# A change to a kernel

A Trainium2 kernel in raw Bass. Each change is traced through the code before it is run; then its result is given, and at the end why.

## The inputs

From the reference program:

~~~python
D_MODEL = 2048
BATCH = 1
SEQ = 256
DEPTH = 1
DEC_BATCH = 8
DEC_SEQ = 1
PAST_LEN = 2048
PAGE_SIZE = 128
CONV_WIDTH = D_MODEL // 2
RET_WIDTH = D_MODEL - CONV_WIDTH
RET_HEADS = 8
RET_HEAD_DIM = RET_WIDTH // RET_HEADS
CONV_K = 3
RET_CHUNK = 128
ROPE_BASE = 10000.0
IN_WIDTH = 3 * CONV_WIDTH + 4 * RET_WIDTH
PEER_HEADS = 8
PEER_NKEYS = 128
PEER_N = PEER_NKEYS * PEER_NKEYS
PEER_QDIM = 256
PEER_HALF = PEER_QDIM // 2
PEER_TOPK = 16
PEER_TOKEN_BLOCK = 128
EPS = 1e-6
GN_EPS = 1e-5
kernel_name = "hymba_conv_retention_peer_step"
_drawn_inputs = setup_inputs
def setup_inputs(seed: int = 0) -> dict:
    key = jax.random.key(seed)
    ks = jax.random.split(key, 16)
    f32 = jnp.float32
    nrm = lambda k, s, sc: jax.random.normal(k, s, f32) * sc
    return {
        'x_prompt': nrm(ks[0], (BATCH, SEQ, D_MODEL), 1.0),
        'x_sample': nrm(ks[1], (DEC_BATCH, DEC_SEQ, D_MODEL), 1.0),
        'state_conv': nrm(ks[2], (DEPTH, DEC_BATCH, CONV_K - 1, CONV_WIDTH), 1.0),
        'state_ret': nrm(ks[3], (DEPTH, DEC_BATCH, RET_HEADS, RET_HEAD_DIM, RET_HEAD_DIM), 1.0),
        'norm_mix_g': 1.0 + nrm(ks[4], (DEPTH, D_MODEL), 0.02),
        'w_in': nrm(ks[5], (DEPTH, D_MODEL, IN_WIDTH), D_MODEL ** -0.5),
        'conv_w': nrm(ks[6], (DEPTH, CONV_K, CONV_WIDTH), CONV_K ** -0.5),
        'ret_gn_g': 1.0 + nrm(ks[7], (DEPTH, RET_WIDTH), 0.02),
        'ret_gn_b': nrm(ks[8], (DEPTH, RET_WIDTH), 0.02),
        'w_out': nrm(ks[9], (DEPTH, D_MODEL, D_MODEL), D_MODEL ** -0.5),
        'norm_ffn_g': 1.0 + nrm(ks[10], (DEPTH, D_MODEL), 0.02),
        'peer_w_q': nrm(ks[11], (DEPTH, D_MODEL, PEER_HEADS * PEER_QDIM), D_MODEL ** -0.5),
        'peer_sub_keys': nrm(ks[12], (DEPTH, PEER_HEADS, 2, PEER_NKEYS, PEER_HALF), PEER_HALF ** -0.5),
        'peer_u': nrm(ks[13], (DEPTH, PEER_N, D_MODEL), D_MODEL ** -0.5),
        'peer_v': nrm(ks[14], (DEPTH, PEER_N, D_MODEL), PEER_HEADS ** -0.5),
        'norm_final_g': 1.0 + nrm(ks[15], (D_MODEL,), 0.02),
    }
def setup_inputs(seed=0):
    import zlib
    import numpy as np
    out = dict(_drawn_inputs(seed))
    spreads = {}
    factors = {'ret_gn_g': 11.877, 'ret_gn_b': 12.096, 'norm_final_g': 20.664, 'norm_ffn_g': 12.939}
    for name, (base, spread) in spreads.items():
        noise = np.random.default_rng([zlib.crc32(name.encode()), seed]).standard_normal(out[name].shape)
        drawn = base * np.exp(spread * noise) if base else spread * noise
        out[name] = __import__('jax').numpy.asarray(drawn.astype(out[name].dtype))
    for name, factor in factors.items():
        out[name] = (out[name] * factor).astype(out[name].dtype)
    return out
~~~

## The kernel

This version passes the check below. Parts that the changes do not touch are left out, as marked.

~~~python
from contextlib import ExitStack, contextmanager
import numpy as np
import concourse.bass as bass
from concourse import mybir
F32 = mybir.dt.float32
F32R = mybir.dt.float32r
U32 = mybir.dt.uint32
BF16 = mybir.dt.bfloat16
ALU = mybir.AluOpType
ACT = mybir.ActivationFunctionType
AX = mybir.AxisListType
P = 128
D = 2048
NPROMPT, NSAMPLE = 256, 8
T = NPROMPT + NSAMPLE
# ... lines 16 to 19 left out
NK, TOPK = 128, 16
# ... lines 21 to 23 left out
HALF = 8
# ... lines 25 to 30 left out
GROUPS = NK // GROUP
SPAN = 64
GB = 8
BATCHES = T // GB
STAGED = 3
# ... lines 36 to 38 left out
PARTS = 3
LEAD = 7
# ... lines 41 to 61 left out
ROUTE_AT = 32
ROUTE = ((LEAD + 1) * GROUP - ROUTE_AT) * T
# ... lines 64 to 85 left out
TOK = ((0, 128), (128, 128), (256, 8))
# ... lines 87 to 133 left out
    def did(self, ins):
        ins.then_inc(self.sem, 1)
        self.k += 1
# ... lines 137 to 146 left out
def build(nc, halves, xT, conv_state, ret_state, norm_mix, conv_w, gn_g, gn_b, norm_ffn, keysT, norm_fin,
          consts, out_yT, out_conv, out_pret, out_sret):
    with ExitStack() as ctx:
# ... lines 150 to 155 left out
        wlo = sb("wlo", [P, RING, HALF, P], F32R)
        xhi = sb("xhi", [P, CH, T], F32R)
        xlo = sb("xlo", [P, CH, T], F32R)
        acc = sb("acc", [P, CH, T])
        keep = sb("keep", [P, KEEP])
        gains = sb("gains", [P, 3, CH])
        stats = sb("stats", [P, 3, T])
        meansq, rstd, newton = stats[:, 0], stats[:, 1], stats[:, 2]
        total = newton
        i1T = sb("i1T", [P, T, 2], BF16)
        i2T = sb("i2T", [P, T, 2], BF16)
        gate_parts = stats[:].rearrange("p a t -> p (a t)").bitcast(BF16)\
            .rearrange("p (n t d) -> p n t d", n=PARTS, d=2)
        iota16 = sb("iota16", [P, NK], BF16)
        pair = sb("pair", [P, 2, T])
        warm = sb("warm", [P, 4])
        r_tok = sb("r_tok", [P, 3])
        mix = ExitStack()
        xghi = sb("xghi", [P, CH, T], F32R, mix)
        xglo = sb("xglo", [P, CH, T], F32R, mix)
        tables = sb("tables", [P, NCONST - KEEP], F32, mix)
        vT = sb("vT", [P, T], F32, mix)
        kT = sb("kT", [P, T], F32, mix)
        qT = sb("qT", [P, T], F32, mix)
        swapped = sb("swapped", [P, 2, T], F32, mix)
        rot = sb("rot", [P, T], F32, mix)
        v_tok = sb("v_tok", [P, 2, P], F32, mix)
        k_tok = sb("k_tok", [P, 2, P], F32, mix)
        vs_all = sb("vs_all", [P, P, NSAMPLE], F32, mix)
        outer = sb("outer", [P, NSAMPLE, P], F32, mix)
        scored = sb("scored", [P, 2, P], F32, mix)
        qx = sb("qx", [P, P], F32, mix)
        state1 = sb("state1", [P, P], F32, mix)
        state2 = sb("state2", [P, P], F32, mix)
        s_old = sb("s_old", [P, NSAMPLE, P], F32, mix)
        s_new = sb("s_new", [P, NSAMPLE, P], F32, mix)
        s_parts = sb("s_parts", [P, PARTS, NSAMPLE, P], BF16, mix)
        s_rest = sb("s_rest", [P, NSAMPLE, P], F32, mix)
        q_parts = sb("q_parts", [P, NSAMPLE, PARTS], BF16, mix)
        q_rest = sb("q_rest", [P, NSAMPLE], F32, mix)
        oT = sb("oT", [P, T], F32, mix)
        dev = sb("dev", [P, T], F32, mix)
        gnorm = sb("gnorm", [P, T], F32, mix)
        silu = sb("silu", [P, T], F32, mix)
        gate_raw = sb("gate_raw", [P, T], F32, mix)
        gn = sb("gn", [P, 2, HEADS], F32, mix)
        cw = sb("cw", [P, HEADS, 3], F32, mix)
        hcs = sb("hcs", [P, T], F32, mix)
        up = sb("up", [P, 2 + NPROMPT], F32, mix)
        us = sb("us", [P, 3, NSAMPLE], F32, mix)
        sconv = sb("sconv", [P, HEADS, 2, NSAMPLE], F32, mix)
        conv_out = sb("conv_out", [P, HEADS, 2 + 2 * NSAMPLE], F32, mix)
        yv = sb("yv", [P, T], F32, mix)
        rx = sb("rx", [P, T], F32, mix)
        rx2 = sb("rx2", [P, T], F32, mix)
        squares = sb("squares", [P, SQ_RING, T], F32, mix)
        mix.close()
        hid = sb("hid", [P, (LEAD + 1) * GROUP, T])
        here = hid[:, LEAD_TILES:].rearrange("p a t -> p (a t)").rearrange("p (i b k t) -> p i b k t", i=2, b=BLOCKS, k=QUAD)
        scope = ExitStack()
        route_mem = sb("route_mem", [P, ROUTE], F32, scope)
        scope.close()
        wexp_hi = sb("wexp_hi", [P, GROUP, T], F32R)
        wexp_lo = sb("wexp_lo", [P, GROUP, T], F32R)
        onehot1 = sb("onehot1", [P, GB, SPAN], BF16)
        gated1 = sb("gated1", [P, 2, PARTS, GB, SPAN], BF16)
        onehot2 = sb("onehot2", [P, 2, GB, P], BF16)
        assert SPAN * STAGED * GB <= GROUP * T
        stages = [sb("stage", [P, SPAN, STAGED * GB])[:],
                  route_mem[:, 0:SPAN * STAGED * GB].rearrange("p (k t) -> p k t", k=SPAN)]
        values = nc.dram_tensor("values", (P, NSAMPLE), F32).ap()
        gates = nc.dram_tensor("gates", (2 * QUADS, P, BLOCKS, QUAD, STAGED * GB), F32).ap()
        def carver(region):
            at = [0]
            def carve(*shape):
                n = int(np.prod(shape))
                at[0] += n
                assert at[0] <= ROUTE
                names = " ".join("abcd"[:len(shape)])
                return region[:, at[0] - n:at[0]].rearrange(f"p ({names}) -> p {names}",
# ... lines 236 to 243 stand in the diff
        idx4 = carve(2, 4, TOPK).bitcast(U32)
        sval = carve(2, HEADS, 2, TOPK)
        sidx = carve(2, HEADS, 2, TOPK)
        cand1 = carve(2, NCAND)
        cand2 = carve(2, NCAND)
        pval = carve(2, TOPK)
        ppos = carve(2, TOPK).bitcast(U32)
        idle = carve(1)
        rows_sb = carve(2, TOPK)
        samp = carve(HEADS, 2, NK)
        packed = carve(2, NK)
        packed2 = carve(2, NK)
        pshift = carve(3, HEADS, TOPK)
        pexp = carve(3, HEADS, TOPK)
        carve = carver(route_mem[:])
        cand = carve(2, HEADS, NCAND)
        places = carve(2, HEADS, TOPK)
        rows16 = carve(TOPK).bitcast(BF16).rearrange("p (n a) -> p n a", n=2)
        marks = carve(SETS * TOPK * TOPK // 2).bitcast(BF16)
        marked = carve(SETS * TOPK * TOPK // 2).bitcast(BF16)
        twin = carve(SETS * TOPK).bitcast(BF16).rearrange("p (m d) -> p m d", d=2)
        row_of = carve(SETS, TOPK)
        keys1 = carve(SETS * TOPK // 2).bitcast(BF16)
        keys2 = carve(SETS * TOPK // 2).bitcast(BF16)
        pkval = carve(2, TOPK)
        pkidx = carve(2, TOPK).bitcast(U32)
        pkids = carve(2, 1, TOPK)
        pkcand = carve(NCAND)
        pkcand2 = carve(NCAND)
        pkpicks = carve(3, TOPK)
        pkbest = pkpicks[:, 0]
        pkpos = carve(TOPK).bitcast(U32)
        pkplaces = carve(1, TOPK)
        picks = carve(3, 3, HEADS, TOPK)
        pickv, pick1, pick2 = (picks[:, n] for n in range(3))
        pgate = carve(3, HEADS, TOPK)
        ptotal = carve(3, HEADS)
        precip = carve(3, HEADS)
        gate_rest = carve(1, T)
        bank = [ctx.enter_context(nc.psum_tensor(f"bank{b}", [P, 512], F32)) for b in range(8)]
        ones, ident, iota = (keep[:, CONSTS[n][0]:sum(CONSTS[n])] for n in ("ones", "ident", "iota"))
        def table(name):
            a, n = CONSTS[name]
            return tables[:, a - KEEP:a - KEEP + n]
        raw_full = [sem(f"raw_full{s}") for s in range(RING)]
        hi_done = sem("hi_done")
        lo_done = sem("lo_done")
        half_used = sem("half_used")
        bank_free = [sem(f"bank_free{b}") for b in range(BANKS)]
        keep_in = sem("keep_in")
        consts_in = sem("consts_in")
        gain_in = sem("gain_in")
        warm_set = sem("warm_set")
        xh_ready = sem("xh_ready")
        x2_ready = sem("x2_ready")
        x2h_ready = sem("x2h_ready")
        r_turned = sem("r_turned")
        r_tok_ready = sem("r_tok_ready")
        silu_done = sem("silu_done")
        x_in = [sem(f"x_in{c}") for c in range(4)]
        keys_in = sem("keys_in")
        sq_ready = sem("sq_ready")
        sq_used = sem("sq_used")
        sq_summed = sem("sq_summed")
        sum_done = sem("sum_done")
        ms_ready = sem("ms_ready")
        root_ready = sem("root_ready")
        norm_ready = sem("norm_ready")
        swap_ready = sem("swap_ready")
        rot_ready = sem("rot_ready")
        values_saved = sem("values_saved")
        values_in = sem("values_in")
        outer_ready = sem("outer_ready")
        state2_ready = sem("state2_ready")
        turned = sem("turned")
        tok_ready = sem("tok_ready")
        att_ready = sem("att_ready")
        st_done = sem("st_done")
        s1_ready = sem("s1_ready")
        snew_ready = sem("snew_ready")
# ... lines 324 to 341 left out
        q_ready = sem("q_ready")
# ... lines 343 to 398 left out
        def _(sp):
# ... lines 400 to 435 left out
            for b, (c, n) in enumerate(FINAL):
# ... lines 437 to 499 left out
        def _(act):
            def hi_half(r, off):
# ... lines 502 to 505 left out
                nc.scalar.copy(whi[:, s], raw[:, s]).then_inc(hi_done, 1)
# ... lines 507 to 524 left out
            def state_part(p, n):
                sem_, of, done = ((snew_ready, s_new, s_part1), (s_rest1, s_rest, s_part2))[n]
                for t in range(2):
                    act.wait_ge(sem_, 2 * p + t + 1)
                    some = slice(4 * t, 4 * t + 4)
                    nc.scalar.copy(s_parts[:, n, some], of[:, some]).then_inc(done, 1)
            def high_y(p):
                act.wait_ge(y_made, p + 1)
                nc.scalar.copy(xhi[:, bass.ds(p, 1), :], yv[:].unsqueeze(1)).then_inc(y_high, 1)
            def swap(k):
                nc.scalar.copy(swapped[0:64, k - 1], bank[k][64:128, 0:T])
                nc.scalar.copy(swapped[64:128, k - 1], bank[k][0:64, 0:T]).then_inc(swap_ready, 1)
# ... lines 537 to 565 left out
            def head(h):
# ... lines 567 to 572 left out
                if att:
                    act.wait_ge(turned, h)
                    nc.scalar.copy(v_tok[:], bank[4][:, 0:2 * P].rearrange("p (c e) -> p c e", c=2))
                    nc.scalar.activation(k_tok[:], bank[5][:, 0:2 * P].rearrange("p (c e) -> p c e", c=2),
                                         ACT.Identity, scale=of_head("zeta", h - 1)).then_inc(tok_ready, 1)
                if norm:
                    root(h)
                if loads_tiles(h) and not first:
                    hi_half(r, 4)
                if att:
                    state_part(h - 1, 0)
                if loads_tiles(h) and not first:
                    hi_half(r, 5)
                if att:
                    act.wait_ge(st_done, h)
                    nc.scalar.copy(state1[:], bank[7][:, 0:P]).then_inc(s1_ready, 1)
                    state_part(h - 1, 1)
                if tiles:
                    tile_done(r, 1)
                    if not first:
                        act.wait_ge(rot_ready, h * 2)
                    swap(1)
                if loads_tiles(h) and not first:
                    ahead(r, 2)
                if att:
                    act.wait_ge(o_done, h)
                    nc.scalar.copy(oT[:, 0:NPROMPT], bank[6][:, 0:NPROMPT]).then_inc(o_ready, 1)
                if tiles:
                    tile_done(r, 2)
                    swap(2)
                if loads_tiles(h) and not first:
                    ahead(r, 3)
                if norm and (not isinstance(h, int) or h <= HEADS):
                    high_y(h - 2)
                if att:
                    act.wait_ge(dev_ready, h)
                    nc.scalar.activation(gnorm[:], dev[:], ACT.Square).then_inc(dsq_ready, 1)
                    act.wait_ge(bank_free[3], h)
                    if not (isinstance(h, int) and h < 2):
                        act.wait_ge(y_made, h - 1)
                    nc.scalar.activation(silu[:], gate_raw[:], ACT.Silu).then_inc(silu_done, 1)
            for h in range(2):
                head(h)
            with act.Fori(2, HEADS) as h:
                head(h)
            head(HEADS)
            r0 = W_CONV // 2
            ahead(r0, BANKS)
            head(HEADS + 1)
            ahead(r0, BANKS + 1)
            high_y(HEADS - 1)
            load_root(1)
            for k in range(BANKS + 2, T_CONV):
                ahead(r0, k)
            r0 = W_OUT // 2
            for c in range(CH):
                ahead(r0, c)
                act.wait_ge(x1_ready, c + 1)
                squares_of(c, CH + c, acc[:, c, :])
                times_gains(1, c)
            samp_sets = samp.rearrange("p h c k -> p (h c) k")
            def scores_out(j, b):
                act.wait_ge(sc_done, j + 1)
                if not isinstance(j, int) or j >= 2:
                    act.wait_ge(top_done, j - 1)
                if isinstance(j, int) and j == 0:
                    act.wait_ge(r_tok_ready, 1)
                for t in range(2):
                    nc.scalar.activation(sc[:, b, t], bank[4 + b][:, t * NK:(t + 1) * NK], ACT.Identity,
                                         scale=r_tok[:, t:t + 1])
                nc.scalar.activation(samp_sets[0:NSAMPLE, bass.ds(j, 1)],
                                     bank[4 + b][0:NSAMPLE, 2 * NK:3 * NK].unsqueeze(1), ACT.Identity,
                                     scale=r_tok[0:NSAMPLE, 2:3]).then_inc(sc_ready, 1)
            r0 = W_Q // 2
            act.wait_ge(keys_in, 32)
            def query_tiles(i):
                for k in range(4):
                    ahead(r0 + i * 2, k)
                    first = isinstance(i, int) and i == 0
                    if first and k == 0:
                        root_of_sum(2)
# ... lines 654 to 660 stand in the diff
                    nc.scalar.copy(xhi[:, bass.ds(i * 4 + k, 1), :], pair[:, k % 2].unsqueeze(1)).then_inc(x2h_ready, 1)
            query_tiles(0)
            with act.Fori(1, SETS // 4) as i:
                query_tiles(i)
            scores_out(SETS - 1, (SETS - 1) % 2)
            def gelu_out(r, k, g):
                tile_done(r, k)
                b = k % BANKS
                nc.scalar.activation(hid[:, slot_of(g, k)], bank[b][:, 0:T].unsqueeze(1), ACT.Gelu)\
                    .then_inc(bank_free[b], 1)
            def stage_out(n):
                act.wait_ge(gb_used, n + 1)
                b, t0 = n // STAGED, n % STAGED * GB
                i = stage_of(b)
                if t0 == 0 and stored_of(b, i):
                    act.wait_ge(gates_stored[i], 16 * stored_of(b, i))
                nc.scalar.copy(stages[i][:, :, t0:t0 + GB], bank[4 + n % 2][:].rearrange("p (t a) -> p a t", t=GB))\
                    .then_inc(gb_out, 1)
            def fetch_gates(g, i):
                wait_gates(act, g // (GROUPS // 2))
                act.dma_start(here[:, i], gates[2 * g + i]).then_inc(gates_in[i], 16)
            for n in range(LEAD_TILES):
                r, k = C_LEAD // 2, n
                ahead(r, k)
                if n == EXP_AT:
                    act.wait_ge(gate_shift, 1)
                    nc.scalar.activation(pexp[:, 0:2], pshift[:, 0:2], ACT.Exp)
                    nc.scalar.activation(pexp[0:NSAMPLE, 2], pshift[0:NSAMPLE, 2], ACT.Exp).then_inc(gate_exp, 1)
                for m in LEAD_BATCHES.get(n - 1, ()):
                    stage_out(m)
                if n == ROUTE_AT:
                    act.wait_ge(picks_turned, 1)
                gelu_out(C_LEAD // 2 + n // GROUP * (GROUP // 2), n % GROUP, n // GROUP)
            for m in LEAD_BATCHES[LEAD_TILES - 1]:
                stage_out(m)
            def weigh_hi(g, j, freed, buf):
                for k in (2 * j, 2 * j + 1):
                    if k == 0:
                        act.wait_ge(half_used, freed)
                    act.wait_ge(gt_ready, g * GROUP + k + 1)
                    nc.scalar.copy(expanded(buf)[0][:, k:k + 1], hid[:, slot_of(g, k)]).then_inc(wh_ready, 1)
                if j % 2 and g + 1 < GROUPS:
                    fetch_gates(g + 1, j // 2)
            def rounds(g):
                r = C_MAIN // 2 + g * (TILES_ROUND // 2)
                for k in range(TILES_ROUND):
                    ahead(r, k)
                    for m in ROUND_BATCHES.get((g, k - 1), ()):
                        stage_out(m)
                    if k < QUAD:
                        weigh_hi(g, k, RING * r, None)
                    elif g == MIXED - 1 and GROUP <= k < GROUP + QUAD:
                        weigh_hi(g + 1, k - GROUP, RING * r + 2 * GROUP, 0)
                    if 0 < k <= GROUP:
                        act.wait_ge(w_ready, g * GROUP + k)
                        gelu_out(r, k - 1, g + LEAD)
            def v_round(g, buf):
                r = C_TAIL // 2 + (g - MIXED) * (GROUP // 2)
                for k in range(GROUP):
                    ahead(r, k)
                    if k < QUAD:
                        weigh_hi(g + 1, k, RING * r, 1 - buf)
            for g in range(MIXED):
                rounds(g)
            for g in range(MIXED, GROUPS - 1):
                v_round(g, (g - MIXED) % 2)
            load_root(2)
            r = C_TAIL // 2 + (GROUPS - 1 - MIXED) * (GROUP // 2)
            for c in range(CH):
                if c % 2 == 0 and c // 2 < GROUP - 1:
                    ahead(r, c // 2)
                act.wait_ge(bank_free[c % BANKS],
                            FREED_TAIL + (GROUPS - 1 - MIXED) * (CH // BANKS) + c // BANKS + 1)
                squares_of(c, 2 * CH + c, acc[:, c, :])
                nc.scalar.activation(acc[:, c, :], acc[:, c, :], ACT.Identity, scale=gains[:, 2, c:c + 1])\
                    .then_inc(y_scaled, 1)
            root_of_sum(3)
        @block.tensor
        def _(pe):
            def half(r, off, out, mh, ml, start, stop, waits=()):
                s = off % RING
                pe.wait_ge(lo_done, RING * r + off + 1)
                for c in range(HALF):
# ... lines 744 to 747 left out
                    mm = nc.tensor.matmul(out, wlo[:, s, c], mh[c], start=False, stop=stop and c == HALF - 1)
                mm.then_inc(half_used, 1)
# ... lines 750 to 762 left out
            def sum_over_partitions(n):
# ... lines 764 to 767 left out
                for i, part in enumerate(parts):
                    if n == 3 and i:
                        pe.wait_ge(sq_ready, 3 * CH)
                    mm = nc.tensor.matmul(bank[7][:, 0:T], ones, part, start=i == 0, stop=i == len(parts) - 1)
                mm.then_inc(sum_done, 1)
            def norm_waits(base):
                return tuple({c: [(norm_ready, base + (s * HALF + c) // 2 + 1)] for c in range(0, HALF, 2)}
                             for s in range(2))
            def turn(p):
                pe.wait_ge(bank_free[0], p + 1)
                pe.wait_ge(rot_ready, 2 * p + 2)
                for t in range(2):
                    nc.tensor.transpose(bank[4][:, t * P:(t + 1) * P], vT[:, t * P:(t + 1) * P], ident)
                for t in range(2):
                    nc.tensor.transpose(bank[5][:, t * P:(t + 1) * P], kT[:, t * P:(t + 1) * P], ident)
                for t in range(2):
                    mm = nc.tensor.matmul(bank[6][:, t * P:(t + 1) * P], kT[:, t * P:(t + 1) * P],
                                          qT[:, t * P:(t + 1) * P], start=True, stop=True)
                mm.then_inc(turned, 1)
            def states(p):
                if not (isinstance(p, int) and p == 0):
                    pe.wait_ge(ms_ready, p)
                pe.wait_ge(tok_ready, p + 1)
                pe.wait_ge(att_ready, p + 1)
                for t in range(2):
                    mm = nc.tensor.matmul(bank[7][:, t * P:(t + 1) * P], k_tok[:, t], v_tok[:, t],
                                          start=True, stop=True)
                mm.then_inc(st_done, 1)
            def outputs(p):
                pe.wait_ge(s1_ready, p + 1)
                nc.tensor.matmul(bank[6][:, 0:P], v_tok[:, 0], scored[:, 0], start=True, stop=True)
                nc.tensor.matmul(bank[6][:, P:2 * P], v_tok[:, 1], scored[:, 1], start=True, stop=False)
                nc.tensor.matmul(bank[6][:, P:2 * P], state1[:], qx[:], start=False, stop=True)
                pe.wait_ge(q_parts_ready, p + 1)
                pe.wait_ge(s_parts_ready, 2 * p + 2)
                for b in range(NSAMPLE):
                    at = NPROMPT + PARTS * b
                    for n in range(PARTS):
                        mm = nc.tensor.matmul(bank[6][:, at:at + PARTS], s_parts[:, n, b], q_parts[:, b],
                                              start=n == 0, stop=n == PARTS - 1)
                mm.then_inc(o_done, 1)
            def mean(p):
                pe.wait_ge(o_ready, p + 1)
                pe.wait_ge(os_ready, p + 1)
                nc.tensor.matmul(bank[7][:, 0:T], ones, oT[:], start=True, stop=True).then_inc(mean_done, 1)
            def variance(p):
                pe.wait_ge(dsq_ready, p + 1)
                nc.tensor.matmul(bank[7][:, 0:T], ones, gnorm[:], start=True, stop=True).then_inc(var_done, 1)
            def head(h):
                r, first = h * 2, isinstance(h, int) and h == 0
                tiles, att, _ = steps_of(h)
                for k, part in enumerate((turn, states, outputs, mean)):
                    if att:
                        part(h - 1)
                    if tiles:
                        tile(r, k, h, k, xghi, xglo, norm_waits(0) if first and k == 0 else ({}, {}),
                             (lambda: sum_over_partitions(1)) if first and k == 2 else None)
                    elif loads_tiles(h):
                        tile(W_CONV // 2, k, W_CONV // BANKS, k, xghi, xglo)
                if att:
                    variance(h - 1)
            for h in range(2):
                head(h)
            with pe.Fori(2, HEADS) as h:
                head(h)
            head(HEADS)
            for k in range(BANKS, T_CONV):
                tile(W_CONV // 2, k, W_CONV // BANKS, k, xghi, xglo)
            def out_tiles(i):
                first = isinstance(i, int) and i == 0
                for k in range(4):
                    w = ({}, {})
                    if first and k == 0:
                        w = tuple({c: [(y_ready, y_turn(s * HALF + c) + 1)] for c in range(HALF)} for s in range(2))
                    if not first:
                        pe.wait_ge(x1_ready, i * 4 + k - 3)
                    tile(W_OUT // 2 + i * 2, k, FREED_U0 if first else None, k, xhi, xlo, w)
            out_tiles(0)
            with pe.Fori(1, CH // 4) as i:
                out_tiles(i)
            def score(j, b):
# ... lines 849 to 856 stand in the diff
                first = isinstance(i, int) and i == 0
                for k in range(4):
                    w = norm_waits(CH // 2) if first and k == 0 else ({}, {})
                    if first:
                        pe.wait_ge(x1_ready, CH - BANKS + k + 1)
                    else:
                        pe.wait_ge(q_ready, i * 4 + k - 3)
                    b = bank[k][:, 0:T]
                    r = W_Q // 2 + i * 2
                    half(r, 2 * k, b, [xghi[:, c, :] for c in range(HALF)], [xglo[:, c, :] for c in range(HALF)],
                         True, False, w[0])
                    if first and k == 0:
                        sum_over_partitions(2)
                    else:
                        if first and k == 1:
                            pe.wait_ge(x2_ready, 1)
                            for t, (t0, n) in enumerate(TOK):
                                mm = nc.tensor.matmul(bank[7][0:n, t:t + 1], rstd[:, t0:t0 + n], ident[:, 0:1],
                                                      start=True, stop=True)
                            mm.then_inc(r_turned, 1)
                            pe.wait_ge(keys_in, 32)
                        score(i * 4 + k - 1, (k - 1) % 2)
                    half(r, 2 * k + 1, b, [xghi[:, HALF + c, :] for c in range(HALF)],
                         [xglo[:, HALF + c, :] for c in range(HALF)], False, True, w[1])
            query_tiles(0)
            with pe.Fori(1, SETS // 4) as i:
                query_tiles(i)
            score(SETS - 1, (SETS - 1) % 2)
            def batch(n, e):
                pe.wait_ge(gb_ready, n + 1)
                if not (isinstance(n, int) and n < 2):
                    pe.wait_ge(gb_out, n - 1)
                for t in range(GB):
                    o = bank[4 + e][:, t * SPAN:(t + 1) * SPAN]
                    for part in range(PARTS):
                        mm = nc.tensor.matmul(o, onehot2[:, e, t], gated1[:, e, part, t],
                                              start=part == 0, stop=part == PARTS - 1)
                mm.then_inc(gb_used, 1)
            for k in range(GROUP):
                if k < BANKS:
                    pe.wait_ge(q_ready, SETS - BANKS + k + 1)
                    b = bank[k][:, 0:T]
                    for s in range(2):
                        w = {c: [(norm_ready, CH + s * HALF + c + 1)] for c in range(HALF)} if k == 0 else {}
                        half(C_LEAD // 2, 2 * k + s, b, [xhi[:, s * HALF + c, :] for c in range(HALF)],
                             [xlo[:, s * HALF + c, :] for c in range(HALF)], s == 0, s == 1, w)
                else:
                    tile(C_LEAD // 2, k, FREED_U0, k, xhi, xlo)
            def lead_tile(g, k):
                tile(C_LEAD // 2 + g * (GROUP // 2), k, FREED_U0 + g * (GROUP // BANKS), k, xhi, xlo)
            with pe.Fori(1, TURN_AT // GROUP) as g:
                for k in range(GROUP):
                    lead_tile(g, k)
            for n in range(TURN_AT // GROUP * GROUP, TURN_AT):
                lead_tile(n // GROUP, n % GROUP)
            pe.wait_ge(picks_ready, 1)
            for b, src in ((4, pick1), (5, pick2), (6, pgate)):
                for t, (t0, n) in enumerate(TOK):
                    flat = src[:, t].rearrange("p h k -> p (h k)")
                    mm = nc.tensor.transpose(bank[b][:, t0:t0 + n], flat[0:n], ident[0:n, 0:n])
            mm.then_inc(picks_turned, 1)
            for n in range(TURN_AT, LEAD_TILES):
                lead_tile(n // GROUP, n % GROUP)
                for m in LEAD_BATCHES.get(n, ()):
                    batch(m, m % 2)
            def v_tiles(r, k0, o4, off0, g, buf, hook):
                w_hi, w_lo = expanded(buf)
                for k in range(GROUP):
                    for s in range(2):
                        off = off0 + 2 * k + s
                        out_free(o4, off)
                        w = {0: [(w_ready, (g + 1) * GROUP)]} if k == 0 and s == 0 else {}
                        half(r, 2 * (k0 + k) + s, bank[off % BANKS][:, 0:T], [w_hi[:, c] for c in range(GROUP)],
                             [w_lo[:, c] for c in range(GROUP)], True, True, w)
                    hook(k0 + k)
            def rounds(g):
                r = C_MAIN // 2 + g * (TILES_ROUND // 2)
                o4 = FREED_MAIN + g * (OUTS_ROUND // BANKS)
                def hook(k):
                    for m in ROUND_BATCHES.get((g, k), ()):
# ... lines 937 to 950 left out
        def _(dve):
# ... lines 952 to 1203 left out
                if c:
                    conv_ahead(3 * j + 3)
            head(HEADS)
            ch.did(v.memset(up[:, 0:2], 0.0))
            channel(0)
            mean_square(1.0 / HD, GN_EPS, bank[7][:, 0:T], [(var_done, HEADS)])
            conv_ahead(BANKS + 1)
            normed(HEADS - 1)
            low_y(HEADS - 1)
            for c in range(1, HEADS):
                channel(c)
            for c in range(CH):
                ahead(W_OUT // 2, c)
                tile_done(W_OUT // 2, c)
                v.tensor_tensor(acc[:, c, :], bank[c % BANKS][:, 0:T], acc[:, c, :], ALU.add).then_inc(x1_ready, 1)
                if c:
                    add_square(c - 1, CH + c - 1, pair[:, (c - 1) % 2])
                    times_gains_low(1, c - 1)
            add_square(CH - 1, 2 * CH - 1, pair[:, 1])
            times_gains_low(1, CH - 1)
            def x2_product(n, e):
                if not (isinstance(n, int) and n < 2):
                    dve.wait_ge(norm_ready, CH + n - 1)
                c = bass.ds(n, 1)
                v.scalar_tensor_tensor(out=pair[:, e:e + 1], in0=acc[:, c, :],
                                       scalar=gains[:, 1, c], in1=rstd.unsqueeze(1),
                                       op0=ALU.mult, op1=ALU.mult).then_inc(x2_ready, 1)
            def x2_low(n, e):
                dve.wait_ge(x2h_ready, n + 1)
                c = bass.ds(n, 1)
                v.tensor_tensor(xlo[:, c, :], pair[:, e:e + 1], xhi[:, c, :].bitcast(F32), ALU.subtract)\
                    .then_inc(norm_ready, 1)
            def hold():
                ch.wait()
                v.memset(idle, 0.0)
            paced = [2 * C_LEAD + 2]
            def pace():
                n = paced[0]
                if n < 2 * (C_LEAD + BATCH_AT - 1) + 2:
                    lo_half(n // RING, n % RING)
                    paced[0] = n + 1
            def no_step():
                pass
            def top16(vals, idx, src, tmp, step=no_step):
                every = range(len(src))
                for t in every:
                    last = v.max(vals[t][:, 0:8], src[t])
                ch.did(last)
                hold()
                for t in every:
                    v.max_index(idx[t][:, 0:8], vals[t][:, 0:8], src[t])
                    last = v.match_replace(tmp[t], vals[t][:, 0:8], src[t], -3.0e38)
                ch.did(last)
                step()
                hold()
                for t in every:
                    last = v.max(vals[t][:, 8:16], tmp[t])
                ch.did(last)
                hold()
                for t in every:
                    last = v.max_index(idx[t][:, 8:16], vals[t][:, 8:16], tmp[t])
                return last
            def top_set(j, b, k, step=no_step):
                dve.wait_ge(sc_ready, j + 1)
                if not (isinstance(j, int) and j == 0):
                    dve.wait_ge(top_done, j)
                ch.wait()
                v.memset(idle, 0.0)
                top16([best4[:, t, k] for t in range(2)], [idx4[:, t, k] for t in range(2)],
                      [sc[:, b, t] for t in range(2)], [sc2[:, t] for t in range(2)], step).then_inc(top_done, 1)
            def keep_sets(i):
                dve.wait_ge(top_done, i * 4 + 4)
                heads = bass.ds(i * 2, 2)
                for t in range(2):
                    b4 = best4[:, t].rearrange("p (h c) k -> p h c k", c=2)
                    i4 = idx4[:, t].rearrange("p (h c) k -> p h c k", c=2)
                    v.tensor_copy(sval[:, t, heads], b4)
                    last = v.tensor_copy(sidx[:, t, heads], i4)
                ch.did(last)
            def query_tiles(i):
# ... lines 1284 to 1289 stand in the diff
                    x2_product(i * 4 + k, k % 2)
                    x2_low(i * 4 + k - 1, (k - 1) % 2)
                    if isinstance(i, int) and k == 1:
                        dve.wait_ge(r_turned, 1)
                        v.tensor_copy(r_tok[:, 0:2], bank[7][:, 0:2])
                        v.tensor_copy(r_tok[0:NSAMPLE, 2:3], bank[7][0:NSAMPLE, 2:3]).then_inc(r_tok_ready, 1)
                    top_set(i * 4 + k - 1, (k - 1) % 2, (k - 1) % 4)
                    if k == 0:
                        keep_sets(i - 1)
            query_tiles(0)
            with ch.fori(1, SETS // 4, 4 * 3 + 1) as i:
                query_tiles(i)
            x2_low(CH - 1, 1)
            pace()
            top_set(SETS - 1, 1, 3, pace)
            keep_sets(SETS // 4 - 1)
            ch.wait()
            pace()
            def sums(out, lists, middle):
                first, second = lists
                at = 0
                for a0, na, nb in RECTS:
                    shape = middle + [na, nb]
                    k = len(middle)
                    place = (slice(None),) * k
                    o = out[place + (slice(at, at + na * nb),)]
                    o = o.rearrange("p (a b) -> p a b", a=na) if k == 1 else o.rearrange("p h (a b) -> p h a b", a=na)
                    last = v.tensor_tensor(o, first[place + (slice(a0, a0 + na),)].unsqueeze(k + 1).to_broadcast(shape),
                                           second[place + (slice(0, nb),)].unsqueeze(k).to_broadcast(shape), ALU.add)
                    at += na * nb
                return last
            def compare(n, m, with_, op):
                shape = [n, m * TOPK, TOPK // 2, 2]
                return v.tensor_tensor(marks[0:n, 0:m * TOPK * TOPK].rearrange("p (q a d) -> p q a d", a=TOPK // 2, d=2),
                                       twin[0:n, 0:m * TOPK].unsqueeze(2).to_broadcast(shape),
                                       with_[0:n].rearrange("p (a d) -> p a d", d=2).unsqueeze(1).to_broadcast(shape),
                                       op)
            def marked_sum(out, n, m, values, step):
                def view(x):
                    return x[0:n, 0:m * TOPK * TOPK].rearrange("p (m k a) -> p m k a", k=TOPK, a=TOPK)
                ch.did(v.tensor_tensor(view(marked), view(marks), values.to_broadcast([n, m, TOPK, TOPK]), ALU.mult))
                step()
                ch.wait()
                ch.did(v.tensor_reduce(out, view(marked), AX.X, ALU.add))
                ch.wait()
            def decode(n, m, places, ids1, ids2, out1, out2, step=no_step):
                def lists(x):
                    return x[0:n, 0:m * TOPK].rearrange("p (m a) -> p m a", a=TOPK)
                def pairs(x):
                    return x.rearrange("p m k -> p (m k)").unsqueeze(2).to_broadcast([n, m * TOPK, 2])
                v.tensor_copy(lists(keys1)[:, :, 0:1], ids1[:, :, 0:1])
                v.tensor_tensor(lists(keys1)[:, :, 1:], ids1[:, :, 1:], ids1[:, :, :TOPK - 1], ALU.subtract)
                v.tensor_copy(lists(keys2), ids2)
                ch.did(v.tensor_copy(twin[0:n, 0:m * TOPK], pairs(places)))
                ch.wait()
                ch.did(compare(n, m, rows16[:, 0], ALU.is_ge))
                ch.wait()
                marked_sum(out1, n, m, lists(keys1).unsqueeze(2), step)
                marked_sum(row_of[0:n, 0:m], n, m, rows16[0:n, 1].unsqueeze(1).unsqueeze(1), step)
                step()
                ch.did(v.tensor_tensor(twin[0:n, 0:m * TOPK], pairs(places), pairs(row_of[0:n, 0:m]), ALU.subtract))
                ch.wait()
                ch.did(compare(n, m, iota16[:, 0:TOPK], ALU.is_equal))
                ch.wait()
                marked_sum(out2, n, m, lists(keys2).unsqueeze(2), step)
            dve.wait_ge(keys_in, 32)
            v.tensor_copy(iota16[:], iota)
            ch.did(v.tensor_copy(rows16, rows_sb))
            for t in range(2):
                last = sums(cand[:, t], (sval[:, t, :, 0], sval[:, t, :, 1]), [P, HEADS])
            ch.did(last)
            def route(h):
                sel = slice(h, h + 1)
                ch.wait()
                ch.did(v.tensor_copy(cand1.unsqueeze(2), cand[:, :, sel]))
                hold()
                ch.did(top16([pval[:, t] for t in range(2)], [ppos[:, t] for t in range(2)],
                             [cand1[:, t] for t in range(2)], [cand2[:, t] for t in range(2)], pace))
                ch.wait()
                v.tensor_copy(pickv[:, 0:2, sel], pval.unsqueeze(2))
# ... lines 1370 to 1472 left out
            def weigh(g, j, buf):
                if j < QUAD:
                    for k in (2 * j, 2 * j + 1):
# ... lines 1476 to 1480 left out
                        one = hid[:, slot_of(g, k)].rearrange("p a t -> p (a t)").rearrange("p (b t) -> p b t", b=BLOCKS)
                        v.tensor_tensor(one, one, here[:, k // QUAD, :, k % QUAD], ALU.mult).then_inc(gt_ready, 1)
                if 0 < j <= QUAD:
                    hi, lo = expanded(buf)
                    for k in (2 * j - 2, 2 * j - 1):
                        dve.wait_ge(wh_ready, g * GROUP + k + 1)
                        v.tensor_tensor(lo[:, k:k + 1], hid[:, slot_of(g, k)], hi[:, k:k + 1].bitcast(F32),
# ... lines 1488 to 1541 left out
def kernel(x_prompt, x_sample, state_conv, state_ret, norm_mix_g, w_in, conv_w, ret_gn_g, ret_gn_b, w_out,
# ... lines 1543 to 1553 left out
    u = a(peer_u)[0].reshape(NK, P, CH, P).transpose(0, 3, 2, 1)
# ... lines 1555 to 1573 left out
    arrays = {
# ... lines 1575 to 1583 left out
        "keysT": np.ascontiguousarray(a(peer_sub_keys)[0].reshape(SETS, NK, P).transpose(2, 0, 1)),
# ... lines 1585 to 1600 left out
~~~

## The check

Each version is built for the chip and then run in the instruction-level simulator with its race detector on. The run must end, and the outputs must be finite and agree with the reference within bounds. A version can fail by a data race, a semaphore race, a deadlock, NaN or inf, wrong values, a read of memory that it has not written, or a refusal by the build. The simulator fills memory that was never written with NaN and refuses most reads of bytes that still belong to an earlier tile.

## Change 1, to the kernel above

~~~diff
--- before.py
+++ after.py
@@ -236,8 +236,10 @@
                                                             **dict(zip("abcd", shape)))
             return carve
         carve = carver(hid[:, ROUTE_AT:].rearrange("p a t -> p (a t)"))
+        qs0 = carve(T)
         keys_sb = carve(SETS, NK)
-        qs = carve(2, T)
+        qs1 = carve(3 * P)
+        qs = (hid[:, ROUTE_AT:].rearrange("p a t -> p (a t)")[:, 0:3 * P], qs1)
         sc = carve(2, 2, NK)
         sc2 = carve(2, NK)
         best4 = carve(2, 4, TOPK)
@@ -654,7 +656,7 @@
                     tile_done(r0 + i * 2, k)
                     if not (first and k < 2):
                         act.wait_ge(sc_done, i * 4 + k - 1)
-                    nc.scalar.copy(qs[:, k % 2], bank[k][:, 0:T]).then_inc(q_ready, 1)
+                    nc.scalar.copy(qs[k % 2][:, 0:T], bank[k][:, 0:T]).then_inc(q_ready, 1)
                     if not (first and k == 0):
                         scores_out(i * 4 + k - 1, (k - 1) % 2)
                     act.wait_ge(x2_ready, i * 4 + k + 1)
@@ -849,8 +851,8 @@
                 pe.wait_ge(q_ready, j + 1)
                 if not isinstance(j, int) or j >= 2:
                     pe.wait_ge(sc_ready, j - 1)
-                for t, (t0, n) in enumerate(TOK):
-                    mm = nc.tensor.matmul(bank[4 + b][0:n, t * NK:(t + 1) * NK], qs[:, b, t0:t0 + n],
+                for t in range(3):
+                    mm = nc.tensor.matmul(bank[4 + b][:, t * NK:(t + 1) * NK], qs[b][:, t * P:(t + 1) * P],
                                           keys_sb[:, j, :], start=True, stop=True)
                 mm.then_inc(sc_done, 1)
             def query_tiles(i):
@@ -1284,6 +1286,7 @@
                 for k in range(4):
                     ahead(W_Q // 2 + i * 2, k)
                     if isinstance(i, int) and k == 0:
+                        ch.did(v.memset(qs1[:, T:3 * P], 0.0))
                         reciprocal_root(HEADS + 2, rstd, bank[7][:, 0:T], 1.0 / D)
                         x2_product(0, 0)
                         continue
~~~

### Trace

1. The diff, hunk by hunk.
- Hunk 1: `qs = carve(2, T)` goes. `qs0 = carve(T)` precedes `keys_sb`, and `qs1 = carve(3 * P)` follows it. `qs[0]` is a view of region columns 0:384.
- Hunk 2: ScalarE copies `bank[k][:, 0:T]` to `qs[k % 2][:, 0:T]`, with `q_ready` unchanged.
- Hunk 3: `score` issues three matmuls with 128-column stationary operands, writing 128 partitions of `bank[4 + b]`.
- Hunk 4: VectorE gains `ch.did(v.memset(qs1[:, T:3 * P], 0.0))`.

2. Layout in fp32 columns of the `hid[:, ROUTE_AT:]` region. T = 264. SETS is left out; `HEADS, 2` in `samp` with eight heads gives 16. `qs0` is 0:264, `keys_sb` 264:2312, `qs1` 2312:2696. The carve grows by 648 − 528 = 120 columns; GROUP is not printed, so the total against `ROUTE` cannot be formed. `qs[0][:, 264:384]` is `keys_sb[:, 0, 0:120]`.

3. Does the copy damage the keys? It writes columns 0:264 only, so `keys_sb` is untouched. Slot reuse: the copy of set j ≥ 2 waits `sc_done ≥ j − 1`, which means sets 0 to j − 2 are scored. For j = 2 the value is 1, for j = 9 it is 8, for j = 15 it is 14. Set j − 2 was the last reader of that slot.

4. Are the extra columns of `qs[0]` written before the read? With t = 2, b = 0 the operand is columns 256:384. The keys load is among the lines left out. TensorE runs `pe.wait_ge(keys_in, 32)` directly before `score(0, 0)`, and that matmul reads `keys_sb[:, 0, :]` under the same wait. ScalarE's copy into 0:264 follows `act.wait_ge(keys_in, 32)`. The tail holds finite key values, ordered by `keys_in`.

5. PSUM. Output columns are 0:384 of 512, inside one bank, partitions 0:128, operands fp32. The Trainium skill, "PSUM — Partial Sum Buffer", states that a first matmul clears bits and leaves data, so three `start=True, stop=True` matmuls coexist. `scores_out` reads `bank[4 + b][0:NSAMPLE, 2 * NK:3 * NK]`, so rows 8:128 of the third block are never read. Bank reuse stays under `pe.wait_ge(sc_ready, j - 1)`, whose increment sits on ScalarE's last read.

6. Is the memset ordered before TensorE reads `qs1[:, 264:384]`? The first read is `score(1, 1)`, at i = 0, k = 2. TensorE passed `pe.wait_ge(x2_ready, 1)` at k = 1. That increment comes from `x2_product(0, 0)`, issued after the memset. The Trainium skill, "VectorE: DVE Perf Modes", warns that the drain between ops is no visibility fence, but TensorE waits on a semaphore here. The order needs no `ch.wait()` between the two, since the increment sits on a later VectorE compute instruction; the body of `reciprocal_root` is left out. It is a dependent chain from `bank[7]` to `rstd`, and the printed VectorE chains separate dependent steps with `ch.did` and `ch.wait`. A second printed route exists: `top_set(0, ...)` runs `ch.wait()` before `top_done` rises, but TensorE learns of that only later than `score(1, 1)`. The wait `pe.wait_ge(x2_ready, 1)` settles the question.

7. Does the extra `ch.did` upset the counts? `did` increments `self.sem` and `self.k` together. The test `isinstance(i, int) and k == 0` holds only in `query_tiles(0)`, outside the loop. The loop constant `4 * 3 + 1` counts three `ch.did` per `top16`, four sets, plus one in `keep_sets`: 13, unaltered.

8. Does the memset hit bytes still live in the mixing scope? `hid` is allocated after `mix.close()`, so it can overlay mix tensors. `xghi` and `xglo` come first, 4224 columns each, and TensorE reads them throughout the query tiles; `times_gains_low(1, ...)` runs just before. The region begins 32 × 264 = 8448 columns into `hid`, exactly past both if `hid` starts where `xghi` does. From there `tables`, `vT` and the other head buffers follow, and the tail 2576:2696 falls among them. Their users on TensorE and ScalarE are the head phase. VectorE reaches the memset after `tile_done(W_OUT // 2, c)` for all 16 tiles, and those tiles wait on `y_ready` and follow `variance` in TensorE program order. `squares` is the last mix tensor, after `s_old`, `s_new`, `outer` and more, well past column 2696 unless `tables` is tiny; even then `vT` to `outer` alone span 3 × 264 + 528 + 264 + 512 + 2048 = 4144 columns.

9. Does the 264-column shift of `keys_sb` matter? The load now covers 264:2312 instead of 0:2048, all inside the range the step 8 arithmetic places among early head buffers. Its waits are left out, so whether they cover 2048:2312 cannot be tested. The later carves move by 120 columns; their first writers follow `sc_done`. The route area is reclaimed at `act.wait_ge(picks_turned, 1)`, after all scores.

10. Weighing. No printed line shows a certain fault: values read from PSUM are unchanged, counts hold and operands are legal. The riskiest new access is TensorE's read of the memset tail in `score(1, 1)`, closed by `pe.wait_ge(x2_ready, 1)`. Second is the shifted keys load. A missing order in either would likely show as a data race, but neither follows from the printed lines. The version is expected to pass.

Verdict before the run: it passes the check (chance of passing: 70 in 100).

### Result

The version passed the check. It also gave the right result on a Trainium2 chip.

## Why change 1 passed

A near version read memory that it had not written, or went out of bounds:

~~~text
RuntimeError: Attempt to read data for sbuf tensor hid (id: 59) accessed memory that's potentially conflicting with
  - tables (line 151, 
~~~

From that version to this one:

~~~diff
--- before.py
+++ after.py
@@ -1287,4 +1287,5 @@
                     ahead(W_Q // 2 + i * 2, k)
                     if isinstance(i, int) and k == 0:
+                        ch.did(v.memset(qs1[:, T:3 * P], 0.0))
                         reciprocal_root(HEADS + 2, rstd, bank[7][:, 0:T], 1.0 / D)
                         x2_product(0, 0)
~~~

The widened `score` loop reads `qs[b][:, t * P:(t + 1) * P]`, so at t = 2 the stationary operand is columns 256:384, while ScalarE's copy writes only `qs[k % 2][:, 0:T]`, columns 0:264. The remaining 120 columns need a writer under the name `hid`. For `qs[0]` they are `keys_sb[:, 0, 0:120]`, read after `pe.wait_ge(keys_in, 32)`. For `qs1` the only printed writer is `ch.did(v.memset(qs1[:, T:3 * P], 0.0))`, at region columns 2576:2696.

The near version lacks that line alone. `hid` is allocated after `mix.close()` and overlays the mixing tensors, and the message says a read of `hid` touched memory conflicting with `tables`. The message does not name the instruction; it is likely the t = 2 matmul of `score(1, 1)`, the first read of those columns. The deciding rule is the check's: most reads of bytes that still belong to an earlier tile are refused, as this one was. The kernel before the change sliced `qs[:, b, t0:t0 + n]`, with n = 8 at t = 2, and never read past column 264 of a slot.

The extra columns only produce rows 8:128 of the third block, and `scores_out` reads `0:NSAMPLE`, so the near version likely gives the same outputs on the chip (not run).

The trace in hindsight. The forecast was right. Steps 4 and 6 decided it by finding a writer for each 120-column tail. The sums of step 8 hold: `vs_all` and `outer` give 1024 columns each, the sum 792 + 528 + 264 + 512 + 2048 is 4144, and the step lists `tables` first among the buffers where the tail falls, which agrees with the message. Step 9 is too broad in saying that the first writers of the later carves follow `sc_done`: no printed line writes `rows_sb`, and the only semaphore wait printed for its reader is `dve.wait_ge(keys_in, 32)`, a count that TensorE also awaits before `score(0, 0)`. Steps 2, 4 and 9 rested on left-out lines, step 8 on a guessed start of `hid`. The pass with the race detector on settles the memset ordering and the shifted keys load for the simulator.

To carry over. When a matmul operand is widened past the columns its producer writes, name the writer of every added column under the current tensor's name, and the wait that orders it before the first read, even where the extra output rows are never used.
